# End-of-branch synchronisation of the MoE overflow path (SP and ACT), with its hand-over to the next weight blocks and the combine

A Trainium2 kernel in raw Bass, reviewed for correctness before it was run.

## The reference

~~~python
import jax, jax.numpy as jnp
from jax import lax
import numpy as np
D_MODEL = 1024
BATCH = 1
SEQ = 512
DEPTH = 2
N_A_LAYERS = DEPTH // 2
N_B_LAYERS = DEPTH - N_A_LAYERS
CONV_WIDTH = 3
N_HEADS = 16
HEAD_DIM = D_MODEL // N_HEADS
N_KV_HEADS = 4
GQA_GROUP = N_HEADS // N_KV_HEADS
CMP_BLOCK = 32
CMP_STRIDE = 16
CMP_HIDDEN = 4 * HEAD_DIM
SEL_BLOCK = 64
SEL_TOP = 16
WINDOW = 512
Q_BLOCK = 128
N_EXPERTS = 16
N_GROUPS = 4
EXPERTS_PER_GROUP = N_EXPERTS // N_GROUPS
TOP_K = 2
D_FF_EXPERT = D_MODEL // 2
ALPHA = (2 * DEPTH) ** 0.25
BETA = (8 * DEPTH) ** -0.25
LN_EPS = 1e-5
NEG = -1e30
FORCE = 1e9
kernel_name = "hybrid_shortconv_nsa_yoco_moe"
def layer_norm(x, g, b):
    xf = x.astype(jnp.float32)
    mu = jnp.mean(xf, -1, keepdims=True)
    var = jnp.mean(jnp.square(xf - mu), -1, keepdims=True)
    y = (xf - mu) * lax.rsqrt(var + LN_EPS)
    return (y * g.astype(jnp.float32) + b.astype(jnp.float32)).astype(x.dtype)
def masked_softmax(s, mask, axis):
    s = jnp.where(mask, s, NEG)
    m = jnp.max(s, axis=axis, keepdims=True)
    e = jnp.where(mask, jnp.exp(s - m), 0.0)
    return e / jnp.maximum(jnp.sum(e, axis=axis, keepdims=True), 1e-30)
def short_conv_mixer(u, w_in, conv_w, conv_b, w_out):
    bch = u @ w_in
    b_gate, c_gate, h = jnp.split(bch, 3, axis=-1)
    z = c_gate * h
    z = lax.conv_general_dilated(
        z, conv_w[:, None, :], window_strides=(1,),
        padding=[(CONV_WIDTH - 1, 0)],
        dimension_numbers=("NWC", "WIO", "NWC"),
        feature_group_count=D_MODEL) + conv_b
    return (b_gate * z) @ w_out
def nsa_shared_kv(s, w_kv, cmp_pe, cmp_w1, cmp_b1, cmp_w2, cmp_b2):
    B, S, _ = s.shape
    kv = (s @ w_kv).reshape(B, S, 6, N_KV_HEADS, HEAD_DIM)
    kv = jnp.transpose(kv, (2, 0, 3, 1, 4))
    k_c, v_c, k_s, v_s, k_w, v_w = kv[0], kv[1], kv[2], kv[3], kv[4], kv[5]
    n_cmp = (S - CMP_BLOCK) // CMP_STRIDE + 1
    idx = jnp.arange(n_cmp)[:, None] * CMP_STRIDE + jnp.arange(CMP_BLOCK)[None, :]
    def compress(t, i):
        blocks = t[:, :, idx] + cmp_pe[i]
        flat = blocks.reshape(B, N_KV_HEADS, n_cmp, CMP_BLOCK * HEAD_DIM)
        hdn = jax.nn.gelu(flat @ cmp_w1[i] + cmp_b1[i])
        return hdn @ cmp_w2[i] + cmp_b2[i]
    kc = compress(k_c, 0)
    vc = compress(v_c, 1)
    n_sel = S // SEL_BLOCK
    ks = k_s.reshape(B, N_KV_HEADS, n_sel, SEL_BLOCK, HEAD_DIM)
    vs = v_s.reshape(B, N_KV_HEADS, n_sel, SEL_BLOCK, HEAD_DIM)
    pad = ((0, 0), (0, 0), (WINDOW, 0), (0, 0))
    kw = jnp.pad(k_w, pad)
    vw = jnp.pad(v_w, pad)
    return kc, vc, ks, vs, kw, vw
def nsa_mixer(u, w_qg, b_g, w_o, kc, vc, ks, vs, kw, vw):
    B, S, _ = u.shape
    f32 = jnp.float32
    qg = u @ w_qg
    q = qg[..., :N_HEADS * HEAD_DIM].reshape(B, S, N_KV_HEADS, GQA_GROUP, HEAD_DIM)
    q = jnp.transpose(q, (0, 2, 3, 1, 4)) * (HEAD_DIM ** -0.5)
    g = jax.nn.sigmoid((qg[..., N_HEADS * HEAD_DIM:] + b_g).astype(f32))
    g = jnp.transpose(g.reshape(B, S, N_KV_HEADS, GQA_GROUP, 3), (0, 2, 3, 1, 4))
    n_cmp = kc.shape[2]
    n_sel = ks.shape[2]
    cmp_start = jnp.arange(n_cmp) * CMP_STRIDE
    cmp_end = cmp_start + CMP_BLOCK - 1
    sel_start = jnp.arange(n_sel) * SEL_BLOCK
    overlap = jnp.clip(
        jnp.minimum(cmp_start[:, None] + CMP_BLOCK, sel_start[None, :] + SEL_BLOCK)
        - jnp.maximum(cmp_start[:, None], sel_start[None, :]), 0, None).astype(f32) / CMP_BLOCK
    n_top = min(SEL_TOP, n_sel)
    bi = jnp.arange(B)[:, None, None, None]
    hi = jnp.arange(N_KV_HEADS)[None, :, None, None]
    jsel = jnp.arange(n_sel)
    def block(i):
        s0 = i * Q_BLOCK
        qb = lax.dynamic_slice_in_dim(q, s0, Q_BLOCK, axis=3)
        gb = lax.dynamic_slice_in_dim(g, s0, Q_BLOCK, axis=3)
        t = s0 + jnp.arange(Q_BLOCK)
        sc = jnp.einsum("bhgqd,bhnd->bhgqn", qb, kc).astype(f32)
        pc = masked_softmax(sc, cmp_end[None, :] <= t[:, None], -1)
        o_c = jnp.einsum("bhgqn,bhnd->bhgqd", pc.astype(vc.dtype), vc)
        imp = jnp.einsum("bhgqn,nj->bhqj", pc, overlap)
        cur = t // SEL_BLOCK
        allowed = jsel[None, :] <= cur[:, None]
        forced = (jsel[None, :] == 0) | (jsel[None, :] == cur[:, None]) | (jsel[None, :] == cur[:, None] - 1)
        score = jnp.where(forced & allowed, FORCE, jnp.where(allowed, imp, NEG))
        top_val, top_idx = lax.top_k(score, n_top)
        sel_ok = top_val > 0.5 * NEG
        kg = ks[bi, hi, top_idx]
        vg = vs[bi, hi, top_idx]
        kpos = top_idx[..., None] * SEL_BLOCK + jnp.arange(SEL_BLOCK)
        ms = sel_ok[..., None] & (kpos <= t[None, None, :, None, None])
        ssel = jnp.einsum("bhgqd,bhqnkd->bhgqnk", qb, kg).astype(f32)
        ps = masked_softmax(ssel, ms[:, :, None], (-2, -1))
        o_s = jnp.einsum("bhgqnk,bhqnkd->bhgqd", ps.astype(vg.dtype), vg)
        kwb = lax.dynamic_slice_in_dim(kw, s0, WINDOW + Q_BLOCK, axis=2)
        vwb = lax.dynamic_slice_in_dim(vw, s0, WINDOW + Q_BLOCK, axis=2)
        wpos = s0 - WINDOW + jnp.arange(WINDOW + Q_BLOCK)
        mw = (wpos[None, :] <= t[:, None]) & (wpos[None, :] > t[:, None] - WINDOW) & (wpos[None, :] >= 0)
        sw = jnp.einsum("bhgqd,bhkd->bhgqk", qb, kwb).astype(f32)
        pw = masked_softmax(sw, mw, -1)
        o_w = jnp.einsum("bhgqk,bhkd->bhgqd", pw.astype(vwb.dtype), vwb)
        o = gb[..., 0:1] * o_c + gb[..., 1:2] * o_s + gb[..., 2:3] * o_w
        return o.astype(u.dtype)
    o = lax.map(block, jnp.arange(S // Q_BLOCK))
    o = jnp.transpose(o, (1, 0, 4, 2, 3, 5)).reshape(B, S, N_HEADS * HEAD_DIM)
    return o @ w_o
def grouped_moe(u, router_w, router_bias, w_gu, w_down):
    B, S, D = u.shape
    f32 = jnp.float32
    tok = u.reshape(-1, D)
    aff = jax.nn.softmax((tok @ router_w).astype(f32), axis=-1)
    biased = aff + router_bias.astype(f32)
    grp_score = lax.top_k(biased.reshape(-1, N_GROUPS, EXPERTS_PER_GROUP), TOP_K)[0].sum(-1)
    best = jnp.argmax(grp_score, axis=-1)
    in_grp = (jnp.arange(N_EXPERTS) // EXPERTS_PER_GROUP)[None, :] == best[:, None]
    _, idx = lax.top_k(jnp.where(in_grp, biased, NEG), TOP_K)
    w = jnp.take_along_axis(aff, idx, axis=-1)
    w = w / jnp.sum(w, -1, keepdims=True)
    comb = jnp.sum(jax.nn.one_hot(idx, N_EXPERTS, dtype=f32) * w[..., None], axis=-2)
    out = jnp.zeros_like(tok)
    for e in range(N_EXPERTS):
        gate, up = jnp.split(tok @ w_gu[e], 2, axis=-1)
        out = out + comb[:, e:e + 1].astype(tok.dtype) * ((jax.nn.silu(gate) * up) @ w_down[e])
    return out.reshape(B, S, D)
def setup_inputs(seed: int = 0) -> dict:
    key = jax.random.key(seed)
    ks = jax.random.split(key, 24)
    f32 = jnp.float32
    D = D_MODEL
    nrm = lambda k, shape, s: jax.random.normal(k, shape, f32) * s
    gate_pattern = jnp.repeat(jnp.array([0.0, 0.0, 1.0, 0.0, 0.0, 1.0], f32), D)
    return {
        "x": nrm(ks[0], (BATCH, SEQ, D), 1.0),
        "c": nrm(ks[1], (BATCH, D), 1.0),
        "ada_w": nrm(ks[2], (DEPTH, D, 6 * D), 0.1 * D ** -0.5),
        "ada_b": gate_pattern[None, :] + nrm(ks[3], (DEPTH, 6 * D), 0.02),
        "ln_g": 1.0 + nrm(ks[4], (DEPTH, 2, D), 0.02),
        "ln_b": nrm(ks[5], (DEPTH, 2, D), 0.02),
        "conv_w_in": nrm(ks[6], (N_A_LAYERS, D, 3 * D), D ** -0.5),
        "conv_w": nrm(ks[7], (N_A_LAYERS, CONV_WIDTH, D), CONV_WIDTH ** -0.5),
        "conv_b": nrm(ks[8], (N_A_LAYERS, D), 0.02),
        "conv_w_out": nrm(ks[9], (N_A_LAYERS, D, D), BETA * D ** -0.5),
        "w_kv": nrm(ks[10], (D, 6 * N_KV_HEADS * HEAD_DIM), D ** -0.5),
        "cmp_pe": nrm(ks[11], (2, CMP_BLOCK, HEAD_DIM), 0.02),
        "cmp_w1": nrm(ks[12], (2, CMP_BLOCK * HEAD_DIM, CMP_HIDDEN), (CMP_BLOCK * HEAD_DIM) ** -0.5),
        "cmp_b1": nrm(ks[13], (2, CMP_HIDDEN), 0.02),
        "cmp_w2": nrm(ks[14], (2, CMP_HIDDEN, HEAD_DIM), CMP_HIDDEN ** -0.5),
        "cmp_b2": nrm(ks[15], (2, HEAD_DIM), 0.02),
        "w_qg": nrm(ks[16], (N_B_LAYERS, D, N_HEADS * HEAD_DIM + 3 * N_HEADS), D ** -0.5),
        "b_g": nrm(ks[17], (N_B_LAYERS, 3 * N_HEADS), 0.02),
        "w_o": nrm(ks[18], (N_B_LAYERS, N_HEADS * HEAD_DIM, D), BETA * (N_HEADS * HEAD_DIM) ** -0.5),
        "router_w": nrm(ks[19], (D, N_EXPERTS), D ** -0.5),
        "router_bias": nrm(ks[20], (N_EXPERTS,), 0.01),
        "w_gu": nrm(ks[21], (DEPTH, N_EXPERTS, D, 2 * D_FF_EXPERT), D ** -0.5),
        "w_down": nrm(ks[22], (DEPTH, N_EXPERTS, D_FF_EXPERT, D), BETA * D_FF_EXPERT ** -0.5),
    }
def reference(x, c, ada_w, ada_b, ln_g, ln_b, conv_w_in, conv_w, conv_b, conv_w_out,
              w_kv, cmp_pe, cmp_w1, cmp_b1, cmp_w2, cmp_b2, w_qg, b_g, w_o,
              router_w, router_bias, w_gu, w_down):
    mod = jnp.einsum("bd,lde->lbe", jax.nn.silu(c), ada_w) + ada_b[:, None, :]
    shared = None
    for l in range(DEPTH):
        sh1, sc1, g1, sh2, sc2, g2 = jnp.split(mod[l][:, None, :], 6, axis=-1)
        u = x * (1.0 + sc1) + sh1
        if l < N_A_LAYERS:
            y = short_conv_mixer(u, conv_w_in[l], conv_w[l], conv_b[l], conv_w_out[l])
        else:
            if l == N_A_LAYERS:
                shared = nsa_shared_kv(x, w_kv, cmp_pe, cmp_w1, cmp_b1, cmp_w2, cmp_b2)
            lb = l - N_A_LAYERS
            y = nsa_mixer(u, w_qg[lb], b_g[lb], w_o[lb], *shared)
        x = layer_norm(ALPHA * x + g1 * y, ln_g[l, 0], ln_b[l, 0])
        u = x * (1.0 + sc2) + sh2
        y = grouped_moe(u, router_w, router_bias, w_gu[l], w_down[l])
        x = layer_norm(ALPHA * x + g2 * y, ln_g[l, 1], ln_b[l, 1])
    return x
_drawn_inputs = setup_inputs
def setup_inputs(seed=0):
    import zlib
    import numpy as np
    out = dict(_drawn_inputs(seed))
    spreads = {}
    factors = {'cmp_pe': 13.681, 'cmp_b1': 5.288, 'cmp_b2': 4.704, 'b_g': 26.675}
    for name, (base, spread) in spreads.items():
        noise = np.random.default_rng([zlib.crc32(name.encode()), seed]).standard_normal(out[name].shape)
        drawn = base * np.exp(spread * noise) if base else spread * noise
        out[name] = __import__('jax').numpy.asarray(drawn.astype(out[name].dtype))
    for name, factor in factors.items():
        out[name] = (out[name] * factor).astype(out[name].dtype)
    return out
~~~

## The kernel before

This version failed with a data race:

~~~text
RaceCondition: Single-core race (core 0)
WRITE(raw_49) without proper synchronization with prior op WRITE(over_wd_140) that updates over0_weights_in to 512, but this WRITE only waited on over0_weights_in >= 480. Both are SDMA packets (numbered per (queue, engine) ring, over the whole run, in the order their producers registered them): prior is packets on HWDGE queue of SP (qSPDynamicHW) engines 0,1,2,3,4,5,6,7,8,9,10,11,12,13,14,15 (#157 on engine 0); current is packets on HWDGE queue of SP (qSPDynamicHW) engines 0,1,2,3,4,5,6,7,8,9,10,11,12,13,14,15 (#158 on engine 0): same ring (engine 0), but no packet from #157 up to (not includi [cut]
Prior Instruction I-423 :  SP DMACopy out=[dt.float32@over_wd_140_set:[[4096, 128], [1024, 4], [1, 1024]], R64[SP_bcreg0_lo:SP_bcreg0_hi]] in=[dt.float32@in_w_down_dram_set:R[SP_tmp_421][[1024, 128], [131072, 4], [1, 1024]], R64[SP_bcreg0_lo:SP_bcreg0_hi]] queue=qSPDynamicHW mode=Copy oob_is_err=True cce_op=AluOpType.bypass single_packet=False ant_dge_precooked=True  update:S[over0_weights_in]+=16
Current Instruction I-429 :  SP DMACopy wait:S[blk_used]>=107 out=[dt.float32@raw_49_set+8192:[[12288, 128], [512, 4], [1, 512]]] in=[dt.float32@in_w_kv_dram_set:[[1536, 128], [196608, 4], [1, 512]]] queue=qSPDynamicHW mode=Copy oob_is_err=True cce_op=AluOpType.bypass single_packet=False ant_dge_precooked=True  update:S[raw_in4]+=16
~~~

Parts that the change does not touch are left out, as marked.

~~~python
from contextlib import ExitStack
import concourse.bass as bass
from concourse import mybir
F32 = mybir.dt.float32
F32R = mybir.dt.float32r
BF16 = mybir.dt.bfloat16
U32 = mybir.dt.uint32
ALU = mybir.AluOpType
ACT = mybir.ActivationFunctionType
AX_X = mybir.AxisListType.X
P = 128
BANK = 512
D = 1024
SEQ = 512
DEPTH = 2
KD = D // P
TT = SEQ // P
NH, HD, NKV = 16, 64, 4
GQA = NH // NKV
NCMP, CMP_STRIDE, CMP_BLOCK = 31, 16, 32
NE, NG, EPG, FF = 16, 4, 4, 512
ALPHA = (2 * DEPTH) ** 0.25
LN_EPS = 1e-5
NEG = -1e30
BLK = 2048
NRAW = 6
NSPLIT = 3
NADA = 4
CAP = 128
LIMIT = 60
EBLK = 6
SH1, SC1, G1, SH2, SC2, G2 = range(6)
C_CW, C_CB, C_B1, C_B2, C_C, C_PE, C_PES = 0, 24, 32, 36, 37, 45, 77
def hybrid_trunk(nc, x, c, ada_w, ada_b, ln_g, ln_b, conv_w_in, conv_w, conv_b, conv_w_out,
# ... lines 35 to 46 left out
    B_CONV = 0
    B_COUT = B_CONV + len(conv_in)
    B_MOE = [B_COUT + len(conv_out), 0]
    B_KV = B_MOE[0] + NE * EBLK
    B_CMP = B_KV + len(kv)
    B_Q = B_CMP + len(cmp1)
    B_O = B_Q + len(qw)
    B_MOE[1] = B_O + len(ow)
    B_END = B_MOE[1] + NE * EBLK
    def shape_block(ap, src):
        return ap.rearrange("p (k n) -> p k n", n=src.shape[2])
    with ExitStack() as ctx:
# ... lines 59 to 70 left out
        def sem(name):
            return ctx.enter_context(nc.semaphore(name))
# ... lines 73 to 86 left out
        KB = 1024
# ... lines 88 to 132 left out
        bank = [ctx.enter_context(nc.psum_tensor(f"bank{i}", [P, BANK], F32)) for i in range(8)]
# ... lines 134 to 151 left out
        ROW_SLOT = {("mod", SC1): 1, ("mod", SH1): 2, ("mod", SC2): 0, ("g", 0): 1, ("b", 0): 2, ("mod", G1): 0,
                    ("mod", G2): 0, ("g", 1): 1, ("b", 1): 2}
        mod_order = [(l, v) for l in range(DEPTH) for v in (SC1, SH1, G1, SC2, SH2, G2)]
        R = {k: i for i, k in enumerate(row_plan)}
# ... lines 156 to 180 left out
        def mm3(o, lh, ll, rh, rl, start, stop):
            nc.tensor.matmul(o, lh, rl, start=start, stop=False)
            nc.tensor.matmul(o, ll, rh, start=False, stop=False)
            return nc.tensor.matmul(o, lh, rh, start=False, stop=stop)
        def link(eng, count, step, ins):
            ins.then_inc(step, 1)
            count[0] += 1
            eng.wait_ge(step, count[0])
        dve_n = [0]
        def small_loads(eng):
# ... lines 191 to 202 left out
        N_SMALL = 8
# ... lines 204 to 222 left out
        N_CONST = 6
# ... lines 224 to 488 left out
        N_CIN = len(conv_in)
        MACS_FIRST, MACS_SLOT = 16, 4
# ... lines 491 to 675 left out
        PAIRS = NE // 2
# ... lines 677 to 773 left out
        def route_dve(dve, s):
            def go(ins):
                link(dve, dve_n, dve_step, ins)
            V = nc.vector
# ... lines 778 to 818 left out
        def places_dve(dve, s):
            def go(ins):
                link(dve, dve_n, dve_step, ins)
            V = nc.vector
# ... lines 823 to 833 left out
        def pass_rows(dve):
            def go(ins):
                link(dve, dve_n, dve_step, ins)
            V = nc.vector
# ... lines 838 to 870 left out
                                     stop=(i == TT - 1))
            m.then_inc(s.tok_mm.sem, 1)
        def list_dve(dve, s, pair, p):
            dve.wait_ge(*s.tok_mm.at(2 * pair + p + 1))
            after(dve, s.xg_in[p], 16 * pair)
            nc.vector.tensor_scalar(tok[:, p, :], bank[7][:, 0:1], bank[7][:, 1:2], None, ALU.add).then_inc(s.tok_made.sem, 1)
        def gather(pool, s, pair, p):
            pool.wait_ge(*s.tok_made.at(2 * pair + p + 1))
            after(pool, s.xg_turned, 2 * pair + p - 1)
            pool.indirect_dma_start(out=xg[:, p, :], out_offset=None, in_=s.u[:, :],
                                    in_offset=bass.IndirectOffsetOnAxis(ap=tok[:, p, :], axis=0)
                                    ).then_inc(s.xg_in[p].sem, 16)
        def rows_pe(pe, s, pair, p):
            pe.wait_ge(*s.xg_in[p].at(16 * pair + 16))
            after(pe, s.xe_lo_made, 2 * pair + p)
            after(pe, s.ht_lo_made, 2 * pair + p - 1)
            pe.wait_ge(*s.tok_made.at(2 * pair + p + 1))
            for k in range(KD):
                m = nc.tensor.transpose(bank[6 + k // 4][:, (k % 4) * P:(k % 4 + 1) * P],
                                        xg[:, p, k * P:(k + 1) * P], ident[:])
            m.then_inc(s.xg_turned.sem, 1)
        def rows_act(act, s, pair, p):
            act.wait_ge(*s.xg_turned.at(2 * pair + p + 1))
            if not isinstance(pair, int) or pair >= 1:
                act.wait_ge(blk_used, s.b0 + EBLK * (2 * pair + p - 2) + 4)
            for h in range(2):
                m = nc.scalar.activation(xe_hi[:, p, 4 * h:4 * h + 4, :],
                                         bank[6 + h][:].rearrange("p (k t) -> p k t", k=4), ACT.Copy)
            m.then_inc(s.xe_hi_made.sem, 1)
        def rows_dve(dve, s, pair, p):
            dve.wait_ge(*s.xe_hi_made.at(2 * pair + p + 1))
            for h in range(2):
                m = nc.vector.tensor_tensor(xe_lo[:, p, 4 * h:4 * h + 4, :],
                                            bank[6 + h][:].rearrange("p (k t) -> p k t", k=4),
                                            xe_hi[:, p, 4 * h:4 * h + 4, :].bitcast(F32), ALU.subtract)
            m.then_inc(s.xe_lo_made.sem, 1)
        def step_block(s, pair, p, i):
            first = s.b0 + 2 + EBLK * p + i
            return (first + 2 * EBLK * pair, first % NRAW, first // NRAW + 2 * EBLK // NRAW * pair,
                    first % NSPLIT)
        def load_part(sp, s, pair, p, i, matrix, e, j):
            b, slot, _, _ = step_block(s, pair, p, i)
            sp.wait_ge(blk_used, b - NRAW + 1)
            sp.dma_start(raw[:, slot, :].rearrange("p (k n) -> p k n", k=2),
                         matrix[s.l, e, j * 2 * P:(j + 1) * 2 * P, :].rearrange("(k p) n -> p k n", p=P)
                         ).then_inc(raw_in[slot], 16)
        def step_load(sp, s, pair, p, first=0, last=False):
            e = 2 * pair + p
            parts = [(w_gu, e, 2), (w_gu, e, 3)]
            if not last:
                parts += [(w_gu, e + 1, 0), (w_gu, e + 1, 1)]
            parts += [(w_down, e, 0), (w_down, e, 1)]
            for i, part in enumerate(parts):
                if i >= first:
                    load_part(sp, s, pair, p, i, *part)
        def step_hi(act, s, pair, p, i):
            b, slot, used, hslot = step_block(s, pair, p, i)
            if not isinstance(b, int) or b < B_END:
                act.wait_ge(raw_in[slot], 16 * used + 16)
                act.wait_ge(blk_used, b - NSPLIT + 1)
                nc.scalar.activation(w_hi[:, hslot, :], raw[:, slot, :], ACT.Copy).then_inc(hi_done, 1)
        def step_lo(dve, s, pair, p, i):
            b, slot, _, hslot = step_block(s, pair, p, i)
            if not isinstance(b, int) or b < B_END:
                dve.wait_ge(hi_done, b + 1)
                nc.vector.tensor_tensor(w_lo[:, slot, :], raw[:, slot, :], w_hi[:, hslot, :].bitcast(F32),
                                        ALU.subtract).then_inc(lo_done, 1)
        def gate_up(pe, s, pair, p, i, q, j):
            b, slot, _, hslot = step_block(s, pair, p, i)
            pe.wait_ge(lo_done, b + 1)
            for kk in range(2):
                k = 2 * j + kk
                for h in range(2):
                    c_ = slice(kk * D + h * FF, kk * D + (h + 1) * FF)
                    m = mm3(bank[2 * q + h][:], xe_hi[:, q, k, :], xe_lo[:, q, k, :], w_hi[:, hslot, c_],
                            w_lo[:, slot, c_], start=(k == 0), stop=(k == KD - 1))
            m.then_inc(blk_used, 1)
        def expert_pe(pe, s, pair, p, last=False):
            e, q = 2 * pair + p, 1 - p
            gate_up(pe, s, pair, p, 0, p, 2)
            if not last:
                rows_pe(pe, s, pair + p, q)
            gate_up(pe, s, pair, p, 1, p, 3)
            if not last:
                pe.wait_ge(*s.xe_lo_made.at(e + 2))
                after(pe, s.h_made, e)
                gate_up(pe, s, pair, p, 2, q, 0)
            if not (isinstance(pair, int) and pair == PAIRS - 1):
                list_pe(pe, s, pair + 1, p)
            if last:
                pe.wait_ge(*s.h_made.at(e))
                pe.wait_ge(*s.oh_made.at(NE + 1))
                for i in range(TT):
                    nc.tensor.transpose(bank[0][:, i * P:(i + 1) * P], woh[:, i, :], ident[:])
            pe.wait_ge(*s.h_made.at(e + 1))
            for k in range(4):
                m = nc.tensor.transpose(bank[6][:, k * P:(k + 1) * P], hh[:, k * P:(k + 1) * P], ident[:])
            m.then_inc(s.h_turned.sem, 1)
            if not last:
                gate_up(pe, s, pair, p, 3, q, 1)
            pe.wait_ge(*s.ht_lo_made.at(e + 1))
            after(pe, s.y_made, e)
            for j in range(2):
                b, slot, _, hslot = step_block(s, pair, p, j + (2 if last else 4))
                pe.wait_ge(lo_done, b + 1)
                for kk in range(2):
                    k = 2 * j + kk
                    for h in range(2):
                        c_ = slice(kk * D + h * BANK, kk * D + (h + 1) * BANK)
                        m = mm3(bank[4 + h][:], ht_hi[:, k, :], ht_lo[:, k, :], w_hi[:, hslot, c_], w_lo[:, slot, c_],
                                start=(k == 0), stop=(k == 3))
                m.then_inc(blk_used, 1)
        def expert_act(act, s, pair, p, last=False):
            e = 2 * pair + p
            if not last:
                rows_act(act, s, pair + p, 1 - p)
            step_hi(act, s, pair, p, 3)
            act.wait_ge(blk_used, s.b0 + EBLK * e + 4)
            after(act, s.h_made, e)
            nc.scalar.activation(sg[:], bank[2 * p][:], ACT.Silu).then_inc(s.sg_made.sem, 1)
            if not last:
                step_hi(act, s, pair, p, 4)
            act.wait_ge(*s.h_turned.at(e + 1))
            nc.scalar.activation(ht_hi[:], bank[6][:].rearrange("p (k t) -> p k t", k=4), ACT.Copy
                                 ).then_inc(s.ht_hi_made.sem, 1)
            if last:
                nc.scalar.activation(woh_t[:], bank[0][:].rearrange("p (i t) -> p i t", t=P), ACT.Copy
                                     ).then_inc(s.end_ready.sem, 1)
                for j in range(2 * TT):
                    m = nc.scalar.activation(dg[:, j, :], ident[:], ACT.Copy, scale=w_far[:, j % 2, j // 2:j // 2 + 1])
                m.then_inc(s.end_ready.sem, 1)
            else:
                for i in range(5, 9):
                    step_hi(act, s, pair, p, i)
            act.wait_ge(blk_used, s.b0 + EBLK * (e + 1) + (0 if last else 2))
            after(act, s.y_out[p], 16 * pair)
            for h in range(2):
                m = nc.scalar.activation(ye[:, p, h * BANK:(h + 1) * BANK], bank[4 + h][:], ACT.Copy)
            m.then_inc(s.y_made.sem, 1)
            if not last:
                act.wait_ge(*s.y_made.at(e + 1))
                act.dma_start(s.y.rearrange("(e t) d -> e t d", t=CAP)[e], ye[:, p, :]).then_inc(s.y_out[p].sem, 16)
        def expert_dve(dve, s, pair, p, last=False):
            e = 2 * pair + p
            if not (isinstance(pair, int) and pair == PAIRS - 1):
                one_hot(dve, s, pair + 1, p)
            if not last:
                rows_dve(dve, s, pair + p, 1 - p)
            else:
                dve.wait_ge(blk_used, s.b0 + EBLK * (NE - 1))
                nc.vector.tensor_tensor(woh[:], oneh[:, 1, :, :], bc(w_end[:], [P, TT, P], 2), ALU.mult
                                        ).then_inc(s.oh_made.sem, 1)
            step_lo(dve, s, pair, p, 3)
            dve.wait_ge(*s.sg_made.at(e + 1))
            after(dve, s.h_turned, e)
            nc.vector.tensor_tensor(hh[:], sg[:], bank[2 * p + 1][:], ALU.mult).then_inc(s.h_made.sem, 1)
            if not last:
                step_lo(dve, s, pair, p, 4)
            dve.wait_ge(*s.ht_hi_made.at(e + 1))
            nc.vector.tensor_tensor(ht_lo[:], bank[6][:].rearrange("p (k t) -> p k t", k=4),
                                    ht_hi[:].bitcast(F32), ALU.subtract).then_inc(s.ht_lo_made.sem, 1)
            if not (isinstance(pair, int) and pair == PAIRS - 1):
                list_dve(dve, s, pair + 1, p)
            if not last:
                for i in range(5, 9):
                    step_lo(dve, s, pair, p, i)
        def begin_pe(pe, s):
            pe.wait_ge(*s.xe_lo_made.at(1))
            gate_up(pe, s, 0, 0, -2, 0, 0)
            gate_up(pe, s, 0, 0, -1, 0, 1)
        def begin_act(act, s):
            step_hi(act, s, 0, 0, 1)
            step_hi(act, s, 0, 0, 2)
        def begin_dve(dve, s):
            step_lo(dve, s, 0, 0, 1)
            step_lo(dve, s, 0, 0, 2)
        def all_experts(eng, body, s):
            body(eng, s, 0, 0)
            body(eng, s, 0, 1)
            with eng.Fori(1, PAIRS - 1) as pair:
                body(eng, s, pair, 0)
                body(eng, s, pair, 1)
            body(eng, s, PAIRS - 1, 0)
            body(eng, s, PAIRS - 1, 1, last=True)
        over_w = at("over_w", [P, KD, D], F32, w_lo_at)
        over_wd = at("over_wd", [P, 4, D], F32, w_lo_at + 32 * KB)
        over_ht = at("over_ht", [P, 4, P], F32, S0 + 16 * KB)
        over_sg = at("over_sg", [P, FF], F32, S0 + 18 * KB)
        over_h = at("over_h", [P, FF], F32, S0 + 20 * KB)
        over_y = at("over_y", [P, TT, D], F32, w_hi_at)
        over_u = u_t
        over_k = at("over_k", [P, NE, TT], F32, S0 + 22 * KB)
        over_tmp = at("over_tmp", [P, TT, NE], F32, S0 + 22 * KB + 512)
        class Over:
            def __init__(self, l):
                (self.weights_in, self.gate_up, self.silu, self.h, self.turned, self.ht, self.down,
                 self.added, self.step) = (
                    sem(f"over{l}_" + n) for n in ("weights_in", "gate_up", "silu", "h", "turned", "ht",
                                                   "down", "added", "step"))
        overs = [Over(l) for l in range(DEPTH)]
        def if_over(eng, s):
            eng.wait_ge(*s.listed.at(3))
            return eng.If(eng.value_load(longest_u[0:1, 0:1], min_val=0, max_val=SEQ) > LIMIT)
        def over_load(sp, s, o, e):
            sp.dma_start(over_w[:], w_gu[s.l, e].rearrange("(k p) n -> p k n", p=P)).then_inc(o.weights_in, 16)
            sp.dma_start(over_wd[:], w_down[s.l, e].rearrange("(k p) n -> p k n", p=P)).then_inc(o.weights_in, 16)
        def over_sp(sp, s):
            o = overs[s.l]
            with if_over(sp, s):
                sp.wait_ge(blk_used, s.b0 + EBLK * NE)
                over_load(sp, s, o, 0)
                with sp.Fori(1, NE) as e:
                    sp.wait_ge(o.down, TT * e)
                    over_load(sp, s, o, e)
        def over_pe(pe, s):
            o = overs[s.l]
            with if_over(pe, s):
                pe.wait_ge(*s.y_made.at(NE))
                with pe.Fori(0, NE) as e:
                    pe.wait_ge(o.weights_in, 32 * e + 32)
                    for i in range(TT):
                        pe.wait_ge(o.added, TT * e + i + 1)
                        for k in range(KD):
                            for h in range(2):
                                m = nc.tensor.matmul(bank[h][:], over_u[:, k, i * P:(i + 1) * P],
                                                     over_w[:, k, h * FF:(h + 1) * FF], start=(k == 0),
                                                     stop=(k == KD - 1))
                        m.then_inc(o.gate_up, 1)
                        pe.wait_ge(o.h, TT * e + i + 1)
                        for k in range(4):
                            m = nc.tensor.transpose(bank[6][:, k * P:(k + 1) * P], over_h[:, k * P:(k + 1) * P],
                                                    ident[:])
                        m.then_inc(o.turned, 1)
                        pe.wait_ge(o.ht, TT * e + i + 1)
                        for k in range(4):
                            for h in range(2):
                                m = nc.tensor.matmul(bank[2 + h][:], over_ht[:, k, :],
                                                     over_wd[:, k, h * BANK:(h + 1) * BANK], start=(k == 0),
                                                     stop=(k == 3))
                        m.then_inc(o.down, 1)
        def over_act(act, s):
            o = overs[s.l]
            with if_over(act, s):
                with act.Fori(0, NE) as e:
                    for i in range(TT):
                        act.wait_ge(o.gate_up, TT * e + i + 1)
                        nc.scalar.activation(over_sg[:], bank[0][:], ACT.Silu).then_inc(o.silu, 1)
                        act.wait_ge(o.turned, TT * e + i + 1)
                        nc.scalar.activation(over_ht[:], bank[6][:].rearrange("p (k t) -> p k t", k=4), ACT.Copy
                                             ).then_inc(o.ht, 1)
        def over_dve(dve, s):
            o, n = overs[s.l], [0]
            def go(ins):
                link(dve, n, o.step, ins)
            V = nc.vector
            with if_over(dve, s):
                dve.wait_ge(blk_used, s.b0 + EBLK * NE)
                go(V.tensor_tensor(over_u[:], over_u[:], bc(acol[:], [P, KD, SEQ], 2), ALU.mult))
                go(V.tensor_tensor(over_u[:], over_u[:], bc(bcol[:], [P, KD, SEQ], 2), ALU.add))
                go(V.tensor_tensor(prow[:], wk[:], wpass[:], ALU.subtract))
                over_k_view = over_k[:].rearrange("p e i -> p i e")
                go(V.tensor_tensor(over_k_view, oh1[:], bc(prow[:, 0, :], [P, TT, NE], 2), ALU.mult))
                go(V.tensor_tensor(over_tmp[:], oh2[:], bc(prow[:, 1, :], [P, TT, NE], 2), ALU.mult))
                go(V.tensor_tensor(over_k_view, over_k_view, over_tmp[:], ALU.add))
                V.memset(over_y[:], 0.0).then_inc(o.added, 1)
                with dve.Fori(0, NE) as e:
                    for i in range(TT):
                        dve.wait_ge(o.silu, TT * e + i + 1)
                        V.tensor_tensor(over_h[:], over_sg[:], bank[1][:], ALU.mult).then_inc(o.h, 1)
                        dve.wait_ge(o.down, TT * e + i + 1)
                        dve.wait_ge(o.added, TT * e + i + 1)
                        for h in range(2):
                            y = over_y[:, i, h * BANK:(h + 1) * BANK]
                            m = V.scalar_tensor_tensor(out=y, in0=bank[2 + h][:], scalar=over_k[:, e, i:i + 1], in1=y,
                                                       op0=ALU.mult, op1=ALU.add)
                        m.then_inc(o.added, 1)
                dve.wait_ge(o.added, TT * NE + 1)
                wait_row(dve, s.ln.gate)
                dve.wait_ge(*s.ln0.done.at(TT))
                for i in range(TT):
                    go(V.tensor_tensor(over_y[:, i, :], over_y[:, i, :], row(s.ln.gate), ALU.mult))
                    go(V.scalar_tensor_tensor(out=xt[:, i, :], in0=over_y[:, i, :], scalar=1.0 / ALPHA,
                                              in1=xt[:, i, :], op0=ALU.mult, op1=ALU.add))
        def moe_sp(sp, s, next_blocks):
            load_part(sp, s, 0, 0, -2, w_gu, 0, 0)
            load_part(sp, s, 0, 0, -1, w_gu, 0, 1)
            load_part(sp, s, 0, 0, 0, w_gu, 0, 2)
            load_part(sp, s, 0, 0, 1, w_gu, 0, 3)
            load_part(sp, s, 0, 0, 2, w_gu, 1, 0)
            load_part(sp, s, 0, 0, 3, w_gu, 1, 1)
            for i in range(TT):
                sp.wait_ge(*s.u_made.at(2 * i + 2))
                sp.dma_start(s.u[i * P:(i + 1) * P, :], us[:, i % 2, :]).then_inc(s.u_out[i % 2].sem, 16)
            step_load(sp, s, 0, 0, first=4)
            step_load(sp, s, 0, 1)
            with sp.Fori(1, PAIRS - 1) as pair:
                step_load(sp, s, pair, 0)
                step_load(sp, s, pair, 1)
            step_load(sp, s, PAIRS - 1, 0)
            step_load(sp, s, PAIRS - 1, 1, last=True)
            over_sp(sp, s)
            for b, src in next_blocks:
                load_block(sp, b, src)
        def moe_pool(pool, s):
            for p in range(2):
                pool.wait_ge(*s.u_out[p].at(32))
            for e in range(NE):
                gather(pool, s, e // 2, e % 2)
                if e == 2:
                    row_load(pool, ("mod", s.l, G2))
                    pool.wait_ge(*s.ln0.done.at(TT))
                    row_free(pool, ("g", s.l, 0), ("b", s.l, 0))
                    row_load(pool, ("g", s.l, 1))
                    row_load(pool, ("b", s.l, 1))
            for p in range(2):
                pool.wait_ge(*s.y_out[p].at(16 * (PAIRS - p)))
            pool.wait_ge(*s.listed.at(2))
            pool.wait_ge(stored, 16 * DEPTH)
            for i in range(TT):
                for k in range(2):
                    pool.indirect_dma_start(out=yg[2 * i + k][:], out_offset=None, in_=s.y[:, :],
                                            in_offset=bass.IndirectOffsetOnAxis(ap=yrow[:, k, i:i + 1], axis=0)
                                            ).then_inc(s.yg_in[i].sem, 16)
            if s.l == 0:
                norm_rows_pool(pool, s.ln, turn_x)
        def moe_act(act, s):
            act.wait_ge(*s.exp_in.at(1))
            nc.scalar.activation(aff[:], aff[:], ACT.Exp).then_inc(s.expd.sem, 1)
            rows_act(act, s, 0, 0)
            begin_act(act, s)
            all_experts(act, expert_act, s)
            over_act(act, s)
            step_hi(act, s, PAIRS - 1, 1, 4)
            for i in range(TT):
                norm_root(act, s.ln, i)
                if s.l == 0:
                    norm_apply(act, s.ln, i)
                    if i >= 1:
                        turn_act_cols(act, turn_x, mod_cols[:, 4, :], mod_cols[:, 5, :], i - 1)
            if s.l == 0:
                turn_act_cols(act, turn_x, mod_cols[:, 4, :], mod_cols[:, 5, :], TT - 1)
            step_hi(act, s, PAIRS - 1, 1, 5)
            step_hi(act, s, PAIRS - 1, 1, 6)
        def moe_dve(dve, s):
            route_dve(dve, s)
            dve.wait_ge(*s.listed.at(1))
            one_hot(dve, s, 0, 0)
            one_hot(dve, s, 0, 1)
            list_dve(dve, s, 0, 0)
            list_dve(dve, s, 0, 1)
            x_rows_dve(dve, s, 0)
            x_rows_dve(dve, s, 1)
            rows_dve(dve, s, 0, 0)
            x_rows_dve(dve, s, 2)
            x_rows_dve(dve, s, 3)
            places_dve(dve, s)
            begin_dve(dve, s)
            all_experts(dve, expert_dve, s)
            over_dve(dve, s)
            step_lo(dve, s, PAIRS - 1, 1, 4)
            wait_row(dve, s.ln.gate)
            for i in range(TT):
                if i >= 1 and s.l == 0:
                    norm_coef(dve, s.ln, i - 1)
                end_residual(dve, s, i)
                norm_stats(dve, s.ln, i)
                if i == TT - 1:
                    row_free(dve, s.ln.gate)
                if s.l == 1:
                    norm_last_dve(dve, s.ln, i)
                elif i >= 2:
                    turn_dve_cols(dve, turn_x, i - 2)
            if s.l == 0:
                norm_coef(dve, s.ln, TT - 1)
                turn_dve_cols(dve, turn_x, TT - 2)
                turn_dve_cols(dve, turn_x, TT - 1)
            step_lo(dve, s, PAIRS - 1, 1, 5)
            step_lo(dve, s, PAIRS - 1, 1, 6)
        def end_residual(dve, s, i):
            dve.wait_ge(*s.comb.at(i + 1))
            y = yg[2 * i]
            for h in range(2):
                c_ = slice(h * BANK, (h + 1) * BANK)
                m = nc.vector.tensor_tensor(y[:, c_], bank[2 * (i % 2) + h][:], row(s.ln.gate)[:, c_], ALU.mult)
            m.then_inc(s.gated.sem, 1)
            dve.wait_ge(*s.gated.at(i + 1))
            nc.vector.scalar_tensor_tensor(out=xt[:, i, :], in0=xt[:, i, :], scalar=ALPHA, in1=y[:], op0=ALU.mult,
                                           op1=ALU.add).then_inc(s.res.sem, 1)
            dve.wait_ge(*s.res.at(i + 1))
        def combine_pe(pe, s, i):
            pe.wait_ge(*s.yg_in[i].at(32))
            if i == 0:
                pe.wait_ge(*s.end_ready.at(2))
            if i >= 2:
                pe.wait_ge(*s.gated.at(i - 1))
            for h in range(2):
                c_ = slice(h * BANK, (h + 1) * BANK)
                o = bank[2 * (i % 2) + h][:]
                nc.tensor.matmul(o, dg[:, 2 * i, :], yg[2 * i][:, c_], start=True, stop=False)
                nc.tensor.matmul(o, dg[:, 2 * i + 1, :], yg[2 * i + 1][:, c_], start=False, stop=False)
            if i == 0:
                pe.wait_ge(*s.y_made.at(NE))
            for h in range(2):
                c_ = slice(h * BANK, (h + 1) * BANK)
                m = nc.tensor.matmul(bank[2 * (i % 2) + h][:], woh_t[:, i, :], ye[:, 1, c_], start=False, stop=True)
            m.then_inc(s.comb.sem, 1)
        def moe_pe(pe, s, proj):
            front_pe(pe, s, proj)
            places_pe(pe, s)
            list_pe(pe, s, 0, 0)
            list_pe(pe, s, 0, 1)
            pe.wait_ge(*s.turn.hi.at(2 * TT))
            pe.wait_ge(*s.tok_made.at(2))
            rows_pe(pe, s, 0, 0)
            begin_pe(pe, s)
            all_experts(pe, expert_pe, s)
            over_pe(pe, s)
            for i in range(TT):
                combine_pe(pe, s, i)
                if s.l == 0 and i >= 1:
                    turn_pe_cols(pe, turn_x, i - 1)
            if s.l == 0:
                turn_pe_cols(pe, turn_x, TT - 1)
        SEL, WIN = 0, 1
        HC = 2
        NC4 = NKV * NCMP
        VW = HD
        vsw = at("vsw", [P, 2, TT, NKV, VW], F32, S0)
        S1 = S0 + (2 * TT * NKV * VW * 4 + 31) // 32 * 32
        kct = at("kct", [P, 4, SEQ], F32, S1)
        fl = at("fl", [P, 16, NC4], F32, S1 + 8 * KB)
        fl_lo = at("fl_lo", [P, 16, NC4], F32R, S1 + 8 * KB)
        fl_hi = at("fl_hi", [P, 16, NC4], F32R, S1 + 16 * KB)
        q2 = at("q2", [P, 2, GQA, SEQ], F32R, S1)
        vo0 = at("vo0", [P, 2, SEQ], F32R, S1 + 16 * KB)
        prob = at("prob", [P, 3, SEQ], F32, S1 + 20 * KB)
        prob_t = at("prob_t", [P, 3, SEQ], F32, S1 + 26 * KB)
        k2 = at("k2", [P, NKV, 4, SEQ], F32R, V0)
        vo = at("vo", [P, NKV, 4, SEQ], F32R, V0)
        w2 = at("w2", [P, 2, HC, HD], F32, U0)
        h1 = at("h1", [P, 2, HC, NC4], F32, U0 + KB)
        kcf = at("kcf", [P, NC4], F32, U0 + 4 * KB)
        wg = at("wg", [P, KD, 3 * NH], F32, S1 + 8 * KB)
        wg_hi = at("wg_hi", [P, KD, 3 * NH], F32R, S1 + 10 * KB)
        gate_t = at("gate_t", [P, SEQ], F32, S1 + 14 * KB)
        wg_lo = at("wg_lo", [P, KD, 3 * NH], F32R, S1 + 12 * KB)
        aat = [A0]
        def anew(name, shape, dt=F32):
            n = 1
            for s in shape[1:]:
                n *= s
# ... lines 1322 to 1532 left out
        SCALE = HD ** -0.5
# ... lines 1534 to 1618 left out
        NUG = 1 + 5 * GQA
        NU = NKV * NUG
        NSG = 1 + 5 * GQA // 2
        NS = NKV * NSG
        PIECES = (((SEL, 3, 0),), ((WIN, 3, 0),), ((SEL, 1, 0), (WIN, 1, 2 * P)),
# ... lines 1624 to 1627 left out
        def unit(u):
            g, j = divmod(u, NUG)
            step = (j - 1) // 2
            return g, step // 5 * 2 + (j - 1) % 2, step % 5, u - g - 1
        def is_cmp(u):
            return u % NUG == 0
# ... lines 1634 to 1714 left out
        MOD_STEP = 3 * NSG + 2
        O_STEPS = (36, 38, 40)
# ... lines 1717 to 2046 left out
_INS = ['x', 'c', 'ada_w', 'ada_b', 'ln_g', 'ln_b', 'conv_w_in', 'conv_w', 'conv_b', 'conv_w_out', 'w_kv', 'cmp_pe',
        'cmp_w1', 'cmp_b1', 'cmp_w2', 'cmp_b2', 'w_qg', 'b_g', 'w_o', 'router_w', 'router_bias', 'w_gu', 'w_down']
def kernel(**inputs):
# ... lines 2050 to 2054 left out
    for name in _INS:
        a = _np.ascontiguousarray(inputs[name])
        arrays[f"in_{name}_dram"] = a
        args.append(nc.dram_tensor(f"in_{name}_dram", a.shape, F32, kind="ExternalInput").ap())
    out = nc.dram_tensor("out_0_dram", (1, SEQ, D), F32, kind="ExternalOutput").ap()
    scratch = {name: nc.dram_tensor(f"scratch_{name}", shape, F32, kind="Internal").ap() for name, shape in
# ... lines 2061 to 2066 left out
~~~

## The change

The overflow path borrows the split-weight ring for its own buffers: `over_w` and `over_wd` lie over the raw/low slots, and `over_y` lies over the high-half slots. The change keeps SP inside the branch until every overflow weight load has landed and been consumed, so that the next layer's blocks cannot land on `over_wd`. It also holds ACT until DVE has run all its linked steps, counted by `OVER_STEPS`, so that the next high-half split cannot overwrite `over_y`. When the branch is not taken, nothing changes.

~~~diff
--- before.py
+++ after.py
@@ -1067,8 +1067,9 @@
                  self.added, self.step) = (
                     sem(f"over{l}_" + n) for n in ("weights_in", "gate_up", "silu", "h", "turned", "ht",
                                                    "down", "added", "step"))
         overs = [Over(l) for l in range(DEPTH)]
+        OVER_STEPS = 6 + 2 * TT
         def if_over(eng, s):
             eng.wait_ge(*s.listed.at(3))
             return eng.If(eng.value_load(longest_u[0:1, 0:1], min_val=0, max_val=SEQ) > LIMIT)
         def over_load(sp, s, o, e):
@@ -1081,8 +1082,10 @@
                 over_load(sp, s, o, 0)
                 with sp.Fori(1, NE) as e:
                     sp.wait_ge(o.down, TT * e)
                     over_load(sp, s, o, e)
+                sp.wait_ge(o.weights_in, 32 * NE)
+                sp.wait_ge(o.down, TT * NE)
         def over_pe(pe, s):
             o = overs[s.l]
             with if_over(pe, s):
                 pe.wait_ge(*s.y_made.at(NE))
@@ -1117,8 +1120,9 @@
                         nc.scalar.activation(over_sg[:], bank[0][:], ACT.Silu).then_inc(o.silu, 1)
                         act.wait_ge(o.turned, TT * e + i + 1)
                         nc.scalar.activation(over_ht[:], bank[6][:].rearrange("p (k t) -> p k t", k=4), ACT.Copy
                                              ).then_inc(o.ht, 1)
+                act.wait_ge(o.step, OVER_STEPS)
         def over_dve(dve, s):
             o, n = overs[s.l], [0]
             def go(ins):
                 link(dve, n, o.step, ins)
~~~

## The check

The check is the build for the chip, then a run in the instruction-level simulator with its race detector on. The run must end, and the outputs must be finite and agree with the reference within bounds. The ways it can end:

A. it passes
B. a data race: two accesses to the same memory (SBUF, PSUM or DRAM) that nothing orders, a PSUM bank conflict among them
C. a semaphore race: a wait that different increments can meet, or an increment or clear that is not ordered with a wait and can change what the wait sees
D. deadlock or hang: instructions wait on each other for ever, whether the build finds the cycle, the simulator stops, or the run times out
E. NaN or inf turns up in an output or on the way
F. wrong values: finite, but they differ from the reference by more than the check allows
G. a read of memory that was never written or still holds another tile's data, or an access out of bounds
H. the build refuses the kernel: no space, an operand or instruction that the hardware rules do not allow, or a check of the builder such as low-precision accumulation
I. the chip stops the program with an error

## The review, before the run

The old report shows that the branch is taken for layer 0: `over0_weights_in` reached 512. The average list has 512·2/16 = 64 rows and `LIMIT` is 60, so the overflow path runs. Its exit therefore has to be ordered on every engine.

**SP, raw ring.** `over_w` and `over_wd` fill 48 KB at `w_lo_at`, which is all six raw slots.
- Sixteen trips of `over_load`, each two DMAs of 16, give 512 = `32 * NE`.
- PE increments `o.down` once per (e, i), giving 64 = `TT * NE`, on the last matmul that reads `over_wd`. The reads of `over_w` come earlier in the same PE stream.
- Block 112 (16 + 96) goes to slot 4 and waits for `blk_used` 107. The two new waits precede it, so the reported race is closed.

**ACT, high-half slots.** `over_y` is 16 KB at `w_hi_at`, which is slots 0 and 1.
- `step_hi(act, s, PAIRS - 1, 1, 4)` handles block 112, whose high slot is 1.
- DVE makes six `go` calls before its loop and 2·4 after it, so `o.step` ends at 14 = `OVER_STEPS`. The `go` calls stand outside the `Fori`, so the Python count matches the run.
- The last `go` follows every read of `over_y`, so this is safe.

**Deadlock.** SP's new waits need PE, which needs loads already issued and ACT/DVE work before and inside the loops. ACT's new wait comes after its own loop. DVE's tail needs `o.added` 65, the gate row (loaded by Pool in the gather loop) and `ln0.done`, which Pool also passes in that loop. No cycle found.

**DVE exit.** `dve.wait_ge(o.added, TT * NE + 1)` matches 1 memset + 64 additions. The next writes to `xt`, in `end_residual`, are on the same engine and linked.

**PE exit, banks 0, 1 and 6.** The last Silu read of bank 0 reaches PE through `o.silu` → DVE → `o.h` 64. DVE's read of bank 1 is `o.h` itself. ACT's read of bank 6 is `o.ht`. PE waits for both 64s, so `combine_pe(0)` may write banks 0 and 1.

**PE exit, banks 2 and 3.** The final overflow product goes to `bank[2 + h]`, and DVE reads it in `V.scalar_tensor_tensor(out=y, in0=bank[2 + h][:], ...)`, then raises `o.added` from 64 to 65.
- PE's last wait on that semaphore is `pe.wait_ge(o.added, TT * e + i + 1)` with e = 15, i = 3, which is 64. That only covers the previous addition. Inside the loop the next trip's wait protects these banks; after the last trip nothing replaces it.
- PE leaves the branch and runs `combine_pe(0)`, then `combine_pe(1)`, whose output is `bank[2 * (i % 2) + h]` = banks 2 and 3 with `start=True`.
- Its waits are `yg_in[0]`, `end_ready` 2, `y_made` NE and `yg_in[1]`. `end_ready` and `y_made` come from ACT before the overflow branch. `yg_in` comes from Pool, which waits on `y_out`, `listed` 2 and `stored`, none of them raised by the overflow arithmetic.
- The `gated` wait starts only at `i >= 2`, and `turn_pe_cols(pe, turn_x, 0)` comes after `combine_pe(1)`.

So DVE's last read of banks 2 and 3 and PE's write for i = 1 have no ordering edge. DVE will probably finish first in time, since PE has six matmuls of `combine_pe(0)` in between. The earlier report compared semaphore values ("only waited on ... >= 480"), so likely timing does not excuse it. The Trainium skill's PSUM page also asks for a semaphore guard per bank and quadrant between engines.

**Other points.** Shapes and dtypes are unchanged. No new memory is read. For layer 1 the extra `step_hi` and `step_lo` fall past `B_END`, and the same PE exit recurs. Numerics of the overflow sum cannot be fully checked here because `pass_rows` is not shown.

Least trusted place: PE's exit from `over_pe` into `combine_pe(1)`, which lacks a wait for `o.added` 65.

A 6%, B 86%, C 1%, D 2%, E 0.5%, F 3%, G 0.5%, H 0.5%, I 0.5%.

Forecast: B

## The result

The version failed with a data race.

~~~text
PsumBankConflict: PSUM bank conflict (core 0): DVE READ(bank2) and the earlier PE WRITE(bank2) both use PSUM bank 2, partitions 0-31, and nothing orders them: the earlier instruction is PE instruction #4112 and engine DVE is only synchronized with PE instructions through #4104. Two engines may not access one 2048-byte PSUM bank within the same 32-partition quadrant at the same time, reads included and whether or not their bytes overlap (here partitions 0-127 on PE and 0-127 on DVE): the bank is one single-ported RAM per partition and the hardware does not arbitrate. On trn2 the NEFF runs to completion and NRT reports TRAINIUM_NC_ERROR_TYPE_PSUM_COLLISION (NRT_EXEC_COMPLETED_WITH_ERR, code 1004), a colliding read can return corrupted data and a colliding Activation or DVE write is mostly dropped; measured for every pairing of a PE write, an Activation read or write and a DVE read or write in one block, clean across quadrants and across banks. Order the two with a semaphore wait, or put them on different banks. (neuron-cc's scheduler fences such pairs, in a pass concourse does not run; Tile serializes the accesses to each PSUM bank.)
Prior Instruction I-7461 :  PE Matmult out=[dt.float32@bank2_set:[[512, 128], [1, 512]]] in=[dt.float32@yg3_103_set:[[1024, 128], [1, 512]], dt.float32@dg_108_set+384:[[1024, 128], [1, 128]]] start_tensor_calc=False stop_tensor_calc=False tile_size=(128, 128) tile_position=(0, 0) 
Current Instruction I-4165 : DVE TensorScalarPtr out=[dt.float32@over_y_144_set+3072:[[4096, 128], [1, 512]]] in=[dt.float32@bank2_set:[[512, 128], [1, 512]], dt.float32@over_k_145_set:R[DVE_tmp_4168][[64, 128], [1, 1]], dt.float32@over_y_144_set+3072:[[4096, 128], [1, 512]]] op0=AluOpType.mult reverse0=False op1=AluOpType.add reverse1=False apply_transpose=False is_tensor_scalar_addr=False is_scalar_tensor_tensor=True is_tensor_tensor_scan=False negate_second_output=False 
~~~

## The repair

A later version passed the same check. Against the failing version:

~~~diff
--- before.py
+++ after.py
@@ -21,19 +21,19 @@
 NE, NG, EPG, FF = 16, 4, 4, 512
 ALPHA = (2 * DEPTH) ** 0.25
 LN_EPS = 1e-5
 NEG = -1e30
 BLK = 2048
 NRAW = 6
 NSPLIT = 3
 NADA = 4
 CAP = 128
-LIMIT = 60
+LIMIT = CAP
 EBLK = 6
 SH1, SC1, G1, SH2, SC2, G2 = range(6)
 C_CW, C_CB, C_B1, C_B2, C_C, C_PE, C_PES = 0, 24, 32, 36, 37, 45, 77
 def hybrid_trunk(nc, x, c, ada_w, ada_b, ln_g, ln_b, conv_w_in, conv_w, conv_b, conv_w_out,
                  w_kv, cmp_pe, cmp_w1, cmp_b1, cmp_w2, cmp_b2, w_qg, b_g, w_o,
                  router_w, router_bias, w_gu, w_down, out, scratch):
     def cols4(w, kh, c0):
         return w.rearrange("(k p) n -> p k n", p=P)[:, 4 * kh:4 * kh + 4, c0:c0 + BANK]
     conv_in = [cols4(conv_w_in[0], kh, part * D + half * BANK)
@@ -1105,18 +1105,19 @@
                                                     ident[:])
                         m.then_inc(o.turned, 1)
                         pe.wait_ge(o.ht, TT * e + i + 1)
                         for k in range(4):
                             for h in range(2):
                                 m = nc.tensor.matmul(bank[2 + h][:], over_ht[:, k, :],
                                                      over_wd[:, k, h * BANK:(h + 1) * BANK], start=(k == 0),
                                                      stop=(k == 3))
                         m.then_inc(o.down, 1)
+                pe.wait_ge(o.added, TT * NE + 1)
         def over_act(act, s):
             o = overs[s.l]
             with if_over(act, s):
                 with act.Fori(0, NE) as e:
                     for i in range(TT):
                         act.wait_ge(o.gate_up, TT * e + i + 1)
                         nc.scalar.activation(over_sg[:], bank[0][:], ACT.Silu).then_inc(o.silu, 1)
                         act.wait_ge(o.turned, TT * e + i + 1)
                         nc.scalar.activation(over_ht[:], bank[6][:].rearrange("p (k t) -> p k t", k=4), ACT.Copy
~~~

## Which parts matter

Each of these was run through the same check:

- only the part of the repair at lines 30 to 30 (from `LIMIT = 60`) of the failing version: passed the check
- only the part of the repair at lines 1114 to 1114 (from `def over_act(act, s):`) of the failing version: passed the check

## Why

The fault is the end of `over_pe`. Inside the overflow loop PE writes each down product into banks 2 and 3 (`bank[2 + h]`), and DVE reads them in `V.scalar_tensor_tensor(out=y, in0=bank[2 + h][:], ...)`. After the second read, `m.then_inc(o.added, 1)` tells PE that both banks are free. PE uses that signal only at the start of the following (e, i) step, through `pe.wait_ge(o.added, TT * e + i + 1)`. The last step has no successor, so no PE wait before the combine's writes to these banks covers its reads.

The counts are these. DVE raises `o.added` once for the memset and once for each of the 64 additions, so it ends at 65. PE's last wait, at e = 15 and i = 3, asks for 64. That covers the memset and 63 additions. PE then writes the last product, raises `o.down` to 64 and leaves the branch.

`combine_pe(0)` comes next and uses banks 0 and 1: four matmuls with `dg`, then two with `woh_t`. `combine_pe(1)` follows directly, because `turn_pe_cols` starts only after it. It writes `bank[2 * (i % 2) + h]`, which is bank 2 and then bank 3. The wait on `gated` applies only for `i >= 2`. Its one wait is for `yg_in[1]`, and the waits of `combine_pe(0)` do not depend on DVE's last addition either.

The message fits this count. DVE is synchronised with PE through #4104, and the earlier instruction is #4112, eight later. Six matmuls of `combine_pe(0)` and two of `combine_pe(1)` make eight, if #4104 is the last overflow matmul. The operands agree: `dg_108_set+384` is `dg[:, 3, :]`, which is index 2·1 + 1, and `yg3` is `yg[3]`. On the DVE side, `over_y_144_set+3072` is i = 3, h = 0. Earlier trips' i = 3 reads are covered by PE's waits, so this is the read of e = 15.

The change did not create this gap. `over_pe` is the same before and after it. The new SP and ACT waits address the raw ring and `over_y`, and neither stands before PE's combine.

The line that cures it is `pe.wait_ge(o.added, TT * NE + 1)` after the loop. It asks for 65, which DVE raises on completion of the last bank 3 read, after the bank 2 read on the same engine. It cannot lock up, because DVE's last addition waits for `o.down` 64, which PE raises before this wait, and otherwise for `o.silu` 64 and DVE's own earlier addition, which PE's last product already needed. Run alone, with `LIMIT` still 60, it passed.

`LIMIT = CAP` also passed alone, but it leaves `over_pe` unsynchronised at its exit. The likely reading is that no list in this input exceeds 128, so the branch is skipped. That avoids the conflict on this input. An input with a longer list would take the same unguarded exit (not run).

The message does not name the layer that raised the report. The earlier report's `over0_weights_in` shows that layer 0 takes the branch, and its exit comes first in program order. Nor does the message settle whether "earlier" means time on a real machine, or what exact count `longest_u` held.

## On a chip

It can do harm on a chip: the Trainium skill's PSUM page says a TensorE write and a VectorE read in one bank and quadrant at the same time end in `PSUM_COLLISION`, status 1004, and the read mostly gets wrong data. If PE's `start=True` matmul goes first, DVE would also add combine data in place of the last expert's product, by the code. Whether the two meet in a real run depends on timing that nothing shown measures.

## The review in hindsight

The review was right in letter and place. The deciding step was to set PE's last wait against DVE's last increment: "PE's last wait on that semaphore is `pe.wait_ge(o.added, TT * e + i + 1)` with e = 15, i = 3, which is 64", while the last read is signalled by 65. It then listed every wait up to the next writer of banks 2 and 3 and found that none passes through DVE's overflow additions. The tool names the same DVE read and a PE write of `combine_pe(1)` on bank 2; the write it names is the second `dg` matmul (`start=False`), one after the `start=True` matmul that the review pointed to.

One remark was weaker: "DVE will probably finish first in time, since PE has six matmuls of `combine_pe(0)` in between." No durations were worked out, and the report calls the PE write the earlier instruction. The forecast did not rest on that remark, because the review went on to say that likely timing is no excuse.

## What to carry to other kernels

When a loop hands a buffer or PSUM bank back through a wait at the top of the next trip, the last trip has no such wait. Compare the final value of the semaphore with the value that each later writer, on each engine, has waited for, directly or through other engines, before its write. When a branch's exit is being repaired, check it for every engine and every shared bank, since fixing SP and ACT here left PE's exit open. A run that passes because a threshold keeps the branch from being taken does not show that the branch is sound.
